# A change to a kernel

A Trainium2 kernel in raw Bass. Each change is traced through the code before it is run; then its result is given, and at the end why.

## The inputs

From the reference program:

~~~python
D_MODEL = 1024
BATCH = 1
SEQ = 256
DEPTH = 2
GRID_W = 64
CTX_LEN = 256
FOURIER_GROUPS = 4
FOURIER_GROUP_DIM = 128
FOURIER_DIM = FOURIER_GROUPS * FOURIER_GROUP_DIM
MLA_HEADS = 8
MLA_NOPE = 64
MLA_ROPE = 32
MLA_QK = MLA_NOPE + MLA_ROPE
MLA_V = 64
MLA_Q_LORA = 384
MLA_KV_LORA = 256
MLA_SCALE = MLA_QK ** -0.5
ROPE_PAIRS = MLA_ROPE // 4
ROPE_BASE = 10000.0
Q_BLOCK = 128
RWKV_HEADS = 8
RWKV_HEAD = 64
RWKV_DIM = RWKV_HEADS * RWKV_HEAD
DECAY_LORA = 64
AAA_LORA = 64
GATE_LORA = 128
RWKV_IN = 3 * RWKV_DIM + DECAY_LORA + AAA_LORA + GATE_LORA
GN_EPS = 64e-5
N_BRANCHES = 3
IN_SIZES = (FOURIER_DIM, MLA_Q_LORA, MLA_KV_LORA, MLA_ROPE, RWKV_IN, D_MODEL, D_MODEL, D_MODEL)
IN_DIM = FOURIER_DIM + MLA_Q_LORA + MLA_KV_LORA + MLA_ROPE + RWKV_IN + N_BRANCHES * D_MODEL
N_EXPERTS = 16
N_GROUPS = 4
EXPERTS_PER_GROUP = N_EXPERTS // N_GROUPS
GROUP_SCORE_TOPK = 2
TOP_K = 2
EXPERT_FF = 512
SHARED_FF = 512
NORM_EPS = 1e-6
F32 = jnp.float32
~~~

The reference program's inputs, by name, type and shape:

~~~text
x: float32 [1, 256, 1024]
c: float32 [1, 1024]
ctx: float32 [1, 256, 1024]
c_ctx: float32 [1024]
w_ada: float32 [2, 1024, 6144]
b_ada: float32 [2, 6144]
norm1_g: float32 [2, 1024]
norm2_g: float32 [2, 1024]
w_in: float32 [2, 1024, 6048]
q_norm_g: float32 [2, 384]
kv_norm_g: float32 [2, 256]
w_uq: float32 [2, 384, 768]
w_ukv: float32 [2, 256, 1024]
rwkv_mu: float32 [2, 1792]
rwkv_w0: float32 [2, 2, 512]
rwkv_w_up: float32 [2, 2, 64, 512]
rwkv_a0: float32 [2, 2, 512]
rwkv_a_up: float32 [2, 2, 64, 512]
rwkv_g_up: float32 [2, 128, 512]
rwkv_k_k: float32 [2, 512]
rwkv_k_a: float32 [2, 512]
rwkv_r_k: float32 [2, 8, 64]
rwkv_gn_g: float32 [2, 512]
rwkv_gn_b: float32 [2, 512]
w_proj_a: float32 [2, 512, 1024]
w_proj_b: float32 [2, 512, 1024]
w_proj_c: float32 [2, 512, 1024]
w_out: float32 [2, 1024, 1024]
router_w: float32 [1024, 16]
router_b: float32 [16]
exp_w_gate: float32 [2, 16, 1024, 512]
exp_w_up: float32 [2, 16, 1024, 512]
exp_w_down: float32 [2, 16, 512, 1024]
sh_w_gate: float32 [2, 1024, 512]
sh_w_up: float32 [2, 1024, 512]
sh_w_down: float32 [2, 512, 1024]
final_norm_g: float32 [1024]
~~~

## The kernel

This version passes the check below. Parts that the changes do not touch are left out, as marked.

~~~python
from contextlib import ExitStack
import math
import numpy as np
import concourse.bass as bass
from concourse import mybir
F32 = mybir.dt.float32
ALU = mybir.AluOpType
ACT = mybir.ActivationFunctionType
AX_X = mybir.AxisListType.X
P = 128
D = 1024
KD = D // P
DEPTH = 2
SEQ, CTX = 256, 256
T = SEQ + CTX
GRID_W = 64
FG, FGD = 4, 128
HEADS, NOPE, ROPE, VD = 8, 64, 32, 64
# ... lines 19 to 22 left out
RD = RH * RN
RJ = RD // P
RIN = 3 * RD + 64 + 64 + 128
RT = RIN // P
NE, NG, EPG, FF = 16, 4, 4, 512
# ... lines 28 to 31 left out
CH = 64
NCH = SEQ // CH
# ... lines 34 to 36 left out
NTAB = max(TILES)
ZEROS = 256
LEVELS = [2, 4, 8, 16, 32]
# ... lines 40 to 44 left out
VEC = {}
_n = 0
for _name, _w in (("n1", 8), ("n2", 8), ("bada", 48), ("qg", 3), ("kvg", 2), ("mu", RT), ("w0", 8), ("a0", 8),
                  ("kk", 4), ("ka", 4), ("rk", 4), ("gng", 4), ("gnb", 4)):
    VEC[_name] = _n
    _n += _w
NVEC = _n
# ... lines 52 to 59 stand in the diff
NCON = _n
NDFT = 2 * FGD + 4 * SEQ
HW = 3 * QK + 2 * NOPE
NSLOT = 3
N_ADA = 12
EARLY = 4
LATE = 2 * N_ADA - EARLY
L_SECOND = ("F", "Q", "KV", "DFT", "UKV")
L_THIRD = ("R", "K", "V", "WAG", "LORA") + tuple(f"MERGE{n}" for n in range(12)) + ("OUT0", "OUT1", "SG", "SU", "SD")
# ... lines 69 to 71 left out
LOAD = {x: n for n, x in enumerate(LOADS)}
assert all(LOAD[x, l] % NSLOT == n for l in range(DEPTH) for x, n in (("SG", 0), ("SU", 1), ("SD", 2), ("LORA", 0)))
def build(nc, xT, cT, vec, fng, rb, rw, w_ada, w_in, headw, w_ukv, lora, w_a, w_b, w_c, w_out,
# ... lines 75 to 77 left out
    with ExitStack() as ctx:
# ... lines 79 to 81 left out
        def sem(name):
            if name not in sems:
                sems[name] = ctx.enter_context(nc.semaphore(name))
            return sems[name]
        ps = ctx.enter_context(nc.psum_tensor("ps", [P, 8, 512], F32))
        X = sb("X", [P, KD, T])
# ... lines 88 to 100 left out
        total = sb("total", [P, 3, 2, RJ])
# ... lines 102 to 110 left out
        def con_(name, w=CH):
            return cons[:, CON[name]:CON[name] + w]
        ident, ones, hsum = con_("ident", P), con_("ones", P), con_("heads", P)
# ... lines 114 to 119 left out
        TOP = 7168
# ... lines 121 to 130 left out
        R, V, KK = (place(TOP + 2048 * n, 4) for n in range(3))
# ... lines 132 to 143 left out
                if taken[n] + units * 256 <= spare[n].shape[1]:
                    taken[n] += units * 256
                    return spare[n][:, taken[n] - units * 256:taken[n]]
            raise AssertionError("no room")
        def quads(x, n=1):
            x = x.rearrange("p (x j n) -> p x j n", x=n, n=CH)
            return x if n > 1 else x[:, 0]
# ... lines 151 to 157 stand in the diff
                 "Vt": [[quads(raw[d][:, 512 * p:512 * p + 256]) for d in range(2)] for p in range(2)],
                 "E3": [[ER[p][d][:, 0] for d in range(2)] for p in range(2)],
                 "Rq": [[ER[p][d][:, 1] for d in range(2)] for p in range(2)],
                 "Bt": [[quads(BK[p][d][:, 0:256]) for d in range(2)] for p in range(2)],
# ... lines 162 to 174 stand in the diff
        sets = [W2, W]
        MT_ = place(SETS, 4, D)
        YT = MT_
        HS = place(SETS + 4096, 4)
        XG, YG = place(SETS + 6144, 2, D), place(SETS + 8192, 2, D)
        XGT = place(SETS + 10240, KD, P)
        SIL, HID, HIDT = (place(SETS + 11264 + 512 * n, 1) for n in range(3))
# ... lines 182 to 192 left out
        batch_of = {n: m for m, (a, b) in enumerate(batches) for n in range(a, b)}
# ... lines 194 to 211 left out
        def handover(who, eng, ins=None):
# ... lines 213 to 231 left out
        def columns(k, d):
            s, c = k // NCH, k % NCH
            return slice((1 - s) * SEQ + (NCH - 1 - c if d else c) * CH, (1 - s) * SEQ + (NCH - 1 - c if d else c) * CH + CH)
        def streams(l, k):
            return k >= NCH or l < DEPTH - 1
        def readouts(l, k):
            return sum(streams(l_, k_) for l_ in range(DEPTH) for k_ in range(STEPS) if (l_, k_) <= (l, k))
        def states(l, k, d):
            return l * (2 * STEPS + 2) + 2 + max(0, 2 * k - 1 + d)
        def nth(N, d, per=1, n=0):
            return 2 * per * N + per * d + n + 1
        def level(N, n, d):
            return 2 * (len(LEVELS) * N + n) + d + 1
        def inverses(N, n, d):
            return 2 * ((len(LEVELS) + 1) * N + n) + d + 1
        def over_pairs(mask):
            return mask.unsqueeze(1).broadcast_to([P, RJ, mask.shape[1]])
        block = ctx.enter_context(nc.Block())
        @block.sync
        def _(sp):
# ... lines 252 to 255 left out
            def rows(ap, k):
# ... lines 257 to 270 left out
            for l in range(DEPTH):
# ... lines 272 to 310 left out
                if l == 0:
                    sp.wait_ge(sem("constants_set"), 4)
                    for at in range(0, D, ZEROS):
                        sp.dma_start(xg[:, at:at + ZEROS].rearrange("(n p) c -> p n c", p=P),
                                     zeros.unsqueeze(1).broadcast_to([P, NTAB + 1, ZEROS])).then_inc(sem("rows_zeroed"), 16)
# ... lines 316 to 345 left out
                pairs = pair_count(sp, l)
# ... lines 347 to 359 left out
        def _(pe):
            mm = nc.tensor.matmul
# ... lines 362 to 392 left out
            for l in range(DEPTH):
# ... lines 394 to 460 left out
                def rotate(i, b):
                    h = l * HEADS + 2 * i + b
                    pe.wait_ge(sem("heads_copied"), 2 * h + 2)
                    mm(ps[0:QK, 0, 0:SEQ], rot[0:QK, :], Qh[0:QK, b, 0:SEQ], start=True, stop=True)\
                        .then_inc(sem("query_turned"), 1)
                def attend(i, b, ahead):
# ... lines 467 to 471 left out
                    def scores(q):
                        k0, k1 = keys(q)
                        mm(ps[:, 3 + q % 2, k0:k1], Qh[0:QK, b, q * P:q * P + P], Kh[0:QK, b, k0:k1],
                           start=True, stop=True).then_inc(sem("scores_ready"), 1)
                    def values(q):
# ... lines 477 to 480 left out
                        for c in range(first, T // P):
                            ins = mm(ps[b * VD:b * VD + VD, 7, q * P:q * P + P],
# ... lines 483 to 487 left out
                    for q in range(n_q):
# ... lines 489 to 503 left out
                        if q:
                            values(q - 1)
                        if n is not None and n + 1 in (N_ADA, 2 * N_ADA):
                            batch_turned(batch_of[n], 2)
                    values(n_q - 1)
# ... lines 509 to 512 left out
                for o in range(RT):
                    n, j = ("R", "K", "V", "WAG")[o // 4], o % 4
# ... lines 515 to 521 left out
                for j in range(RJ):
                    pe.wait_ge(sem("key_squares"), RJ * l + j + 1)
                    mm(ps[:, j, :], hsum, B[0][:, j, :], start=True, stop=True).then_inc(sem("key_sums"), 1)
                loaded(pe, l, "LORA")
                pe.wait_ge(sem("decay_input"), 2 * (l + 1))
                for u in range(2 * RJ):
                    j, d = u // 2, u % 2
                    for half in range(2):
                        if 2 * u + half >= 4:
                            pe.wait_ge(sem("lora_gates"), 16 * l + 2 * u + half - 3)
                        mm(ps[:, 4 + (2 * u + half) % 4, :], slot(l, "LORA")[:, d * RD + j * P:d * RD + j * P + P], DA[:, half, :],
                           start=True, stop=True).then_inc(sem("lora_up"), 1)
# ... lines 534 to 597 stand in the diff
                        for d in range(2):
                            pe.wait_ge(sem("blocks"), level(N, n, d))
                            pe.wait_ge(sem("inverse"), inverses(N, n, d))
                            if n == 0:
# ... lines 602 to 608 stand in the diff
                            update(k - 1, n - 3)
# ... lines 610 to 617 stand in the diff
                        correct(k - 1)
                    levels(k)
                correct(STEPS - 1)
                for d in range(2):
                    readout(STEPS - 1, d)
                for d in range(2):
                    update(STEPS - 1, d)
                handover("pe", pe)
                for j in range(RJ):
                    pe.wait_ge(sem("bonus_input"), RJ * l + j + 1)
                    mm(ps[:, 4 * (j % 2), 0:w], hsum, TS[:, 0, 0:w], start=True, stop=True)
                    mm(ps[:, 4 * (j % 2) + 1, 0:w], hsum, Y[:, j, 0:w], start=True, stop=True)
                    mm(ps[:, 4 * (j % 2) + 2, 0:w], slot(l, "LORA")[:, 1024 + j * P:1024 + j * P + P], GX[:, 0, 0:w],
                       start=True, stop=True).then_inc(sem("head_sums"), 1)
                    pe.wait_ge(sem("centred_squares"), RJ * l + j + 1)
                    mm(ps[:, 4 * (j % 2) + 3, 0:w], hsum, TS[:, 1, 0:w], start=True, stop=True).then_inc(sem("head_vars"), 1)
                handover("pe", pe)
                o = 24 * l
                for g in range(2):
                    for b, branch in enumerate((FO, AO, Y)):
# ... lines 638 to 649 left out
                for j in range(KD):
                    if j % 4 == 0:
                        loaded(pe, l, f"OUT{j // 4}")
                    product(j, w, weights(l, f"OUT{j // 4}", 512, j % 4), lambda k: M[:, k, 0:w], KD)\
# ... lines 654 to 658 left out
                for t in range(nt):
                    for k in range(KD):
                        ins = mm(ps[:, 7, t * NE:t * NE + NE], H[:, k, t * P:t * P + P], rws[:, k, :],
# ... lines 662 to 682 left out
                for t in range(nt):
                    for q in range(t + 1):
                        mm(ps[:, 7, t * NE:t * NE + NE], cons[:, CON["before"]:CON["before"] + P] if q == t else ones,
                           rt[2][:, q * NE:q * NE + NE], start=(q == 0), stop=(q == t))
                for t in range(nt):
                    ins = mm(ps[:, 7, 128:128 + NE], ones, rt[2][:, t * NE:t * NE + NE], start=(t == 0), stop=(t == nt - 1))
# ... lines 689 to 705 left out
                pairs = pair_count(pe, l)
# ... lines 707 to 757 left out
        def _(act):
# ... lines 759 to 763 left out
            def norm(w, l=0, n=None):
                nonlocal norms
                for k in range(0, KD, 2):
                    act.activation(H[:, k, 0:w], X[:, k, 0:w], ACT.Square).then_inc(sem("squares0"), 1)
# ... lines 768 to 784 left out
            for l in range(DEPTH):
# ... lines 786 to 789 left out
                for o, out_ in enumerate(dst):
                    act.wait_ge(sem("ina_ready"), 10 * l + o + 1)
                    act.copy(out_, ps[0:out_.shape[0], o % 8, 0:out_.shape[1]]).then_inc(sem("ina_copied"), 1)
                handover("act", act, act.copy(dummy[:, 1:2], epst[:, 0:1]))
                base = sum(four[:l])
                for u, (g, q) in enumerate((g, q) for g in range(FG) for q in range(four[l] // FG)):
                    act.wait_ge(sem("fourier_ready"), base + u + 1)
                    act.copy(FO[:, g, q * SEQ:q * SEQ + SEQ], ps[:, 2 + u % 2, 0:SEQ]).then_inc(sem("fourier_out"), 1)
# ... lines 798 to 811 left out
                def copy_head(i, b):
                    act.wait_ge(sem(f"heads_made{b}"), l * (HEADS // 2) + i + 1)
                    act.copy(Qh[0:QK, b, 0:w], ps[0:QK, 0, 0:w]).then_inc(sem("heads_copied"), 1)
                    act.copy(Kh[0:NOPE, b, :], ps[0:NOPE, 1, :]).then_inc(sem("heads_copied"), 1)
                def attend(i, b, ahead):
# ... lines 817 to 826 left out
                    for q in range(n_q):
# ... lines 828 to 832 left out
                        if n is not None and n + 1 in (N_ADA, 2 * N_ADA):
                            act.wait_ge(sem("ada_cols"), batch_of[n])
                            act.wait_ge(sem("ada_rows"), n + 1)
                            act.copy(ROW[:, 0, :], ps[:, 2, :]).then_inc(sem("ada_copied"), 1)
                        k0 = 0 if q < SEQ // P else SEQ
                        act.wait_ge(sem("probs_turned"), qbase + q + 1)
                        act.copy(PT[:, q % 2, k0:T], ps[:, 5 + q % 2, k0:T]).then_inc(sem("probs_copied"), 1)
                copy_head(0, 0)
                head_rounds(attend)
                handover("act", act, act.copy(dummy[:, 1:2], epst[:, 0:1]))
                for o in range(RT):
# ... lines 844 to 848 left out
                    act.copy(PP[:, o % 2, 0:n, 1:SEQ + 1], ps[:, o % 8, 0:n * SEQ].rearrange("p (s n) -> p s n", s=n))\
                       .then_inc(sem("rin_copied"), 1)
                handover("act", act, act.copy(dummy[:, 1:2], epst[:, 0:1]))
                for j in range(RJ):
                    act.wait_ge(sem("key_sums"), RJ * l + j + 1)
                    rsqrt(B[1][:, j, :], ps[:, j, :], 1, 1).then_inc(sem("key_rstd"), 1)
                act.copy(DA[64:128, 1, :], WA[64:128, 0, :])
                act.activation(DA[0:64, 0, :], WA[0:64, 0, :], ACT.Tanh).then_inc(sem("decay_input"), 1)
                act.activation(GX[:, 0, 0:w], GX[:, 0, 0:w], ACT.Sigmoid)
                for u in range(2 * RJ):
                    j, d = u // 2, u % 2
                    for half, (out_, v) in enumerate(((LW[d][:, j, :], "w0"), (TS[:, u % 2, :], "a0"))):
                        act.wait_ge(sem("lora_up"), 16 * l + 2 * u + half + 1)
                        if half and u >= 2:
                            act.wait_ge(sem("rates_used"), 8 * l + u - 1)
                        col = VEC[v] + d * RJ + j
                        act.activation(out_, ps[:, 4 + (2 * u + half) % 4, :], ACT.Sigmoid, bias=vecs[:, l, col:col + 1])\
                           .then_inc(sem("lora_gates"), 1)
                act.preload_act_table_set("natural_log_exp_and_others")
                handover("act", act, act.copy(dummy[:, 1:2], epst[:, 0:1]))
                flat = lambda x: x.rearrange("p j n -> p (j n)")
                part = lambda d, n, x: ps[:, 4 * d + n, 256 * x:256 * x + 256]
                def log_decays(k):
                    for d in range(2):
                        if k >= 2:
                            act.wait_ge(sem("rhs"), nth(l * STEPS + k - 2, d))
                        act.copy(TWICE["E3"][k % 2][d], LW[d][:, :, columns(k, d)]).then_inc(sem("decays"), 1)
                def decays(k, d):
                    act.wait_ge(sem("cumulated"), nth(l * STEPS + k, d))
                    act.activation(flat(TWICE["Rq"][k % 2][d]), flat(ONCE["L"][d]), ACT.Exp, scale=-DECAY)\
                       .then_inc(sem("exps"), 1)
                def decays_before(k, d):
                    act.wait_ge(sem("before"), nth(l * STEPS + k, d))
                    x = flat(TWICE["E3"][k % 2][d])
                    act.activation(x, x, ACT.Exp, scale=-DECAY).then_inc(sem("exps"), 1)
                def growths(k, d):
                    x = flat(ONCE["L"][d])
                    act.wait_ge(sem("exps"), nth(l * STEPS + k, d, 3, 1))
                    act.activation(x, x, ACT.Exp, scale=DECAY).then_inc(sem("exps"), 1)
# ... lines 888 to 895 stand in the diff
                    for d in range(2):
                        act.wait_ge(sem("rhs"), nth(N, d))
                        act.activation(flat(ONCE["RHS"][d]), part(d, 3, 0), ACT.Copy, scale=-1.0).then_inc(sem("rhs_copied"), 1)
                    for d in range(2):
                        act.wait_ge(sem("u"), nth(N, d))
                        act.copy(flat(ONCE["U"][d]), part(d, 3, 1)).then_inc(sem("u_copied"), 1)
                log_decays(0)
# ... lines 903 to 906 left out
                for k in range(STEPS):
                    N = l * STEPS + k
                    more = k + 1 < STEPS
                    turns(k)
                    if k:
                        correct(k - 1)
                    for n in range(len(LEVELS)):
                        for d in range(2):
                            act.wait_ge(sem("joined"), level(N, n, d))
                            act.copy(flat(ONCE["P"][d]), part(d, 3, 0)).then_inc(sem("joined_copied"), 1)
                        if more and n == 0:
                            log_decays(k + 1)
                        if more and n == 2:
                            decays(k + 1, 0)
                        if more and n == 3:
                            decays_before(k + 1, 0)
                            growths(k + 1, 0)
                            decays(k + 1, 1)
                            decays_before(k + 1, 1)
                            growths(k + 1, 1)
                correct(STEPS - 1)
                handover("act", act, act.copy(dummy[:, 1:2], epst[:, 0:1]))
                for j in range(RJ):
                    act.wait_ge(sem("head_vars"), RJ * l + j + 1)
                    rsqrt(B[0][:, j, 0:w], ps[:, 4 * (j % 2) + 3, 0:w], RN, 2).then_inc(sem("head_rstd"), 1)
                handover("act", act, act.copy(dummy[:, 1:2], epst[:, 0:1]))
# ... lines 933 to 939 left out
                handover("act", act, act.copy(dummy[:, 1:2], epst[:, 0:1]))
                handover("act", act, act.copy(dummy[:, 1:2], epst[:, 0:1]))
# ... lines 942 to 945 left out
                for t in range(nt):
                    at = sum(nqt[:l]) + t
                    act.wait_ge(sem("tokens_turned"), at + 1)
                    for half in range(2):
                        act.copy(MT_[:, t, 512 * half:512 * half + 512], ps[:, 2 * (t % 2) + half, :])\
# ... lines 951 to 959 left out
                def copy_rows(b, count):
                    act.wait_ge(sem(f"rows_turned{b}"), count)
                    act.copy(XGT[:, 0:4, 0:tr], ps[:, 0, :].rearrange("p (k n) -> p k n", n=P)[:, :, 0:tr])\
# ... lines 963 to 966 left out
                pairs = pair_count(act, l)
# ... lines 968 to 972 left out
                with act.Fori(0, pairs) as i:
                    it = pairs_before + i
                    for b in range(2):
# ... lines 976 to 981 left out
                        act.copy(HIDT[:, 0, 0:groups * P], ps[:, 4, 0:groups * P]).then_inc(sem("hidden_copied"), 1)
                        act.wait_ge(sem("tile_half"), jt + 1)
                        act.wait_ge(sem("result_free"), jt + 1)
                        act.copy(YG[:, b, 0:(groups - 1) * 256], ps[:, 5, 0:(groups - 1) * 256]).then_inc(sem("result_copied"), 1)
                act.preload_act_table_set("natural_log_exp_and_others")
                pairs_before = pairs_before + pairs
                for b in range(2):
                    wait_apart(act, f"rows_loaded{b}", 16 * (pairs_before + (l + 1) * (2 - b)))
                handover("act", act, act.copy(dummy[:, 1:2], epst[:, 0:1]))
            norm(SEQ)
        @block.vector
        def _(dve):
# ... lines 994 to 998 left out
            def odd_squares(w):
                for k in range(1, KD, 2):
                    tt(H[:, k, 0:w], X[:, k, 0:w], X[:, k, 0:w], ALU.mult).then_inc(sem("squares1"), 1)
            def norm(w, l, n, between=None):
# ... lines 1003 to 1006 left out
                for k in range(KD):
                    tt(H[:, k, 0:w], X[:, k, 0:w], RS[:, 0, 0:w], ALU.mult).then_inc(sem("normed"), 1)
# ... lines 1009 to 1013 left out
            for l in range(DEPTH):
# ... lines 1015 to 1080 left out
                def attend(i, b, ahead):
# ... lines 1082 to 1104 left out
                    half = slice(b * VD, b * VD + VD)
                    dve.tensor_copy(AO[half, i, 0:w], ps[half, 7, 0:w])\
# ... lines 1107 to 1113 left out
                for o in range(RT):
                    dst = [R, K1, V][o // 4][:, o % 4, :] if o < 12 else (WA, GX)[o - 12][:, 0, :]
# ... lines 1116 to 1127 left out
                for j in range(RJ):
                    link(ts(KK[:, j, :], K1[:, j, :], vec_("kk", j), None, ALU.mult))
                    tt(B[0][:, j, :], KK[:, j, :], KK[:, j, :], ALU.mult).then_inc(sem("key_squares"), 1)
                for j in range(RJ):
                    dve.wait_ge(sem("key_rstd"), RJ * l + j + 1)
                    link(tt(KK[:, j, :], KK[:, j, :], B[1][:, j, :], ALU.mult))
                for u in range(2 * RJ):
# ... lines 1135 to 1141 left out
                flat = lambda x: x.rearrange("p j n -> p (j n)")
                half = lambda d, n, x: ps[:, 4 * d + n, 256 * x:256 * x + 256].rearrange("p (j n) -> p j n", n=CH)
                def cumulate(k, d):
                    N, p = l * STEPS + k, k % 2
                    lw, L, first = TWICE["E3"][p][d], ONCE["L"][d], TWICE["Rq"][p][d]
                    dve.wait_ge(sem("decays"), nth(N, d))
                    if N:
                        dve.wait_ge(sem("keys"), nth(N - 1, d))
                    if k >= 2 and streams(l, k - 2):
                        dve.wait_ge(sem("readout"), 2 * readouts(l, k - 2) - 1 + d)
                    if d == 0:
                        dve.tensor_tensor_scan(flat(L), con_("reset", RJ * CH), flat(lw), 0.0,
                                               ALU.mult, ALU.add).then_inc(sem("cumulated"), 1)
                    else:
                        link(dve.tensor_tensor_scan(flat(first), con_("reset", RJ * CH), flat(lw), 0.0,
                                                    ALU.mult, ALU.add))
                        link(tt(L, lw, first, ALU.subtract))
                        tt(L, L, first[:, :, CH - 1:CH].broadcast_to([P, RJ, CH]), ALU.add)\
                            .then_inc(sem("cumulated"), 1)
                def totals(k, d):
                    N, p = l * STEPS + k, k % 2
                    end = CH - 1 if d == 0 else 0
                    dve.wait_ge(sem("exps"), nth(N, d, 3))
                    dve.tensor_copy(total[:, k % 3, d, :].unsqueeze(2), TWICE["Rq"][p][d][:, :, end:end + 1])\
                       .then_inc(sem("totals"), 1)
                def operands(k, d):
# ... lines 1168 to 1191 stand in the diff
                    if k:
                        dve.wait_ge(sem("rhs"), nth(N - 1, d))
                    tt(ONCE["Gak"][d], half(d, 1, 0), over_pairs(con_(f"strict{d}")), ALU.mult).then_inc(sem("masked"), 1)
                def grow(k, n, d):
                    N, p = l * STEPS + k, k % 2
                    dve.wait_ge(sem("grown"), level(N, n, d))
                    if n < len(LEVELS) - 1:
                        both = XX[p][d].rearrange("p x j n -> p (x j n)")
                        tt(both, both, ps[:, 4 * d + 2, :], ALU.add).then_inc(sem("inverse"), 1)
                    else:
                        tt(TWICE["XT"][p][d], TWICE["XT"][p][d], half(d, 2, p), ALU.add).then_inc(sem("inverse"), 1)
                def read(k, d):
                    if streams(l, k):
                        dve.wait_ge(sem("readout"), 2 * readouts(l, k) - 1 + d)
                        y = Y[:, :, columns(k, d)]
                        link(tt(y, y, half(d, 1, 0), ALU.add))
                        dve.nop().then_inc(sem("read"), 1)
                def update(k, d):
                    N, p = l * STEPS + k, k % 2
                    state = ONCE["S"][d]
                    dve.wait_ge(sem("step"), nth(N, d))
                    link(tt(state, state, half(d, 0, 0), ALU.add))
                    tt(state, state, total[:, k % 3, d, :].unsqueeze(2).broadcast_to([P, RJ, CH]), ALU.mult)\
# ... lines 1215 to 1221 left out
                for k in range(STEPS):
# ... lines 1223 to 1227 left out
                    for n in range(len(LEVELS)):
# ... lines 1229 to 1260 left out
                for j in range(RJ):
                    bank = 4 * (j % 2)
                    dve.wait_ge(sem("head_sums"), RJ * l + j + 1)
# ... lines 1264 to 1269 left out
                    dve.wait_ge(sem("head_rstd"), RJ * l + j + 1)
# ... lines 1271 to 1300 left out
                wide = lambda x, n, q: x[:, 0:n].unsqueeze(2).broadcast_to([P, n, q])
                prio = cons[:, CON["prio"]:CON["prio"] + NE]
# ... lines 1303 to 1369 left out
                link(tt(rt[5][:, 0:NTAB // 2], over_.rearrange("p (n b) -> p n b", b=2)[:, :, 0],
                        upto[:, NE - 1:NE].broadcast_to([P, NTAB // 2]), ALU.is_lt))
# ... lines 1372 to 1374 left out
                for j in range(KD):
                    dve.wait_ge(sem("down_ready"), KD * l + j + 1)
                    for s in range(nt // 2):
                        x = X[:, j, s * SEQ:s * SEQ + SEQ]
# ... lines 1379 to 1387 left out
                pairs = pair_count(dve, l)
                copy_rows(0, pairs_before + l + 2)
                with dve.Fori(0, pairs) as i:
# ... lines 1391 to 1399 left out
                for t in range(nt):
# ... lines 1401 to 1406 left out
                    for k in range(KD):
                        x = X[:, k, t * P:t * P + P]
# ... lines 1409 to 1411 left out
                pairs_before = pairs_before + pairs
            odd_squares(SEQ)
            dve.wait_ge(sem("rstd"), 2 * DEPTH + 1)
            for k in range(KD):
                ins = stt(H[:, k, 0:SEQ], X[:, k, 0:SEQ], fngs[:, k:k + 1], RS[:, 0, 0:SEQ], ALU.mult, ALU.mult)
# ... lines 1417 to 1419 left out
        def _(pool):
            tt = pool.tensor_tensor
            over = lambda: handover("pool", pool, pool.memset(dummy[:, 2:3], 0.0))
            for n, eps in enumerate((EPS, 1e-12, GN_EPS)):
                pool.memset(epst[:, n:n + 1], eps).then_inc(sem("constants_set"), 1)
            pool.memset(zeros, 0.0).then_inc(sem("constants_set"), 1)
            for n, (name, count) in enumerate((
# ... lines 1427 to 1432 left out
            for l in range(DEPTH):
# ... lines 1434 to 1436 left out
                    ins = pool.memset(PP[:, :, :, col:col + 1], 0.0)
                ins.then_inc(sem("rin_padded"), 1)
                over()
                pool.memset(Y[:, :, :], 0.0)
                for d in range(2):
                    pool.memset(ONCE["S"][d], 0.0).then_inc(sem("state"), 1)
# ... lines 1443 to 1455 stand in the diff
                def decays_before(k, d):
                    N = l * STEPS + k
                    pool.wait_ge(sem("cumulated"), nth(N, d))
                    x = TWICE["E3"][k % 2][d]
                    tt(x, ONCE["L"][d], x, ALU.subtract).then_inc(sem("before"), 1)
                def queries(k, d):
                    if not streams(l, k):
                        return
                    N = l * STEPS + k
                    pool.wait_ge(sem("totals"), nth(N, d))
                    pool.wait_ge(sem("exps"), nth(N, d, 3))
                    x = TWICE["Rq"][k % 2][d]
                    tt(x, R[:, :, columns(k, d)], x, ALU.mult).then_inc(sem("queries"), 1)
                for d in range(2):
                    decays_before(0, d)
                for d in range(2):
                    queries(0, d)
                for k in range(STEPS):
                    more = k + 1 < STEPS
                    for n in range(len(LEVELS)):
# ... lines 1476 to 1479 left out
                    if more:
                        decays_before(k + 1, 1)
                        for d in range(2):
                            queries(k + 1, d)
# ... lines 1484 to 1499 left out
                pairs = pair_count(pool, l)
                with pool.Fori(0, pairs) as i:
# ... lines 1502 to 1522 left out
                pairs_before = pairs_before + pairs
            over()
def constants():
    con = np.zeros((P, NCON), np.float64)
    def put(name, a):
        con[0:a.shape[0], CON[name]:CON[name] + a.shape[1]] = a
    part = np.arange(P)
    put("ident", np.eye(P))
    put("ones", np.ones((P, P)))
    put("groups", part[:, None] % 32 == np.arange(32)[None])
    put("heads", (part[:, None] // RN == part[None] // RN) * 1.0)
    rot = np.zeros((QK, QK))
    half = ROPE // 4
    for axis in range(2):
        for n in range(half):
            first = NOPE + axis * 2 * half + n
            rot[first + half, first] = -1.0
            rot[first, first + half] = 1.0
    put("rot", rot)
    a, b = np.arange(P)[:, None] % CH, np.arange(CH)[None]
    put("minus0", -1.0 * (a < b))
    put("minus1", -1.0 * (a > b))
    put("incl0", a <= b)
    put("incl1", a >= b)
    put("strict0", a < b)
    put("strict1", a > b)
    def level(n):
        return (a // (2 * n) == b // (2 * n)) & (a // n != b // n)
# ... lines 1551 to 1557 stand in the diff
    put("before", part[:, None] < part[None])
    put("over", np.tile(np.arange(NTAB) - NE, (P, 1)))
    put("first", np.tile(np.arange(NTAB) * (np.arange(NTAB) < NE), (P, 1)))
    put("nth", np.tile(np.arange(NE), (P, 1)))
    put("prio", np.tile(np.arange(NE, 0, -1.0), (P, 1)))
    t = np.arange(SEQ)
    inv = (10000.0 ** (-np.arange(half, dtype=np.float32) / np.float32(half))).astype(np.float32)
    ang = np.stack([t // GRID_W, t % GRID_W], -1).astype(np.float32)[..., None] * inv
# ... lines 1566 to 1574 left out
def kernel(**inputs):
# ... lines 1576 to 1579 left out
    def cols(x):
# ... lines 1581 to 1583 left out
    xT = cols(tok).transpose(0, 2, 1).reshape(P, KD * T)
    cT = cols(np.stack([a["c"][0], a["c_ctx"]])).transpose(0, 2, 1).reshape(P, KD * 2)
# ... lines 1586 to 1588 left out
    vec = np.concatenate([cols(x) for x in parts], 2).reshape(P, L * NVEC)
# ... lines 1590 to 1593 left out
    arrays = dict(
        xT=xT, cT=cT, vec=vec, fng=cols(a["final_norm_g"]), rb=np.tile(a["router_b"][None], (P, 1)),
# ... lines 1596 to 1609 left out
~~~

## The check

Each version is built for the chip and then run in the instruction-level simulator with its race detector on. The run must end, and the outputs must be finite and agree with the reference within bounds. A version can fail by a data race, a semaphore race, a deadlock, NaN or inf, wrong values, a read of memory that it has not written, or a refusal by the build. The simulator fills memory that was never written with NaN and refuses most reads of bytes that still belong to an earlier tile.

## Change 1, to the kernel above

~~~diff
--- before.py
+++ after.py
@@ -52,8 +52,8 @@
 CON = {}
 _n = 0
 for _name, _w in (("ident", P), ("ones", P), ("groups", 32), ("heads", P), ("rot", P), ("minus0", CH), ("minus1", CH),
-                  ("incl0", CH), ("incl1", CH), ("strict0", CH), ("strict1", CH), ("pair0", CH), ("pair1", CH), ("eye", CH),
-                  ("lev1", CH), *((f"lev{b}", CH) for b in LEVELS), ("reset", RJ * CH), ("prio", NE),
+                  ("incl0", CH), ("incl1", CH), ("strict0", CH), ("strict1", CH), ("pair0", CH), ("pair1", CH), ("pair2", CH), ("eye", CH),
+                  *((f"lev{b}", CH) for b in LEVELS), ("reset", RJ * CH), ("prio", NE),
                   ("before", P), ("over", NTAB), ("first", NTAB), ("nth", NE), ("cos", SEQ), ("sin", SEQ)):
     CON[_name] = _n
     _n += _w
@@ -151,7 +151,6 @@
         inv = [piece(3) for d in range(2)]
         raw = [piece(3) for d in range(2)]
         XX = [[quads(inv[d][:, 256 * p:256 * p + 512], 2) for d in range(2)] for p in range(2)]
-        MV = [[raw[d][:, 256 * p:256 * p + 512] for d in range(2)] for p in range(2)]
         ER = [[quads(piece(2), 2) for d in range(2)] for p in range(2)]
         BK = [[piece(2) for d in range(2)] for p in range(2)]
         TWICE = {"XT": [[quads(inv[d][:, 512 * p:512 * p + 256]) for d in range(2)] for p in range(2)],
@@ -162,13 +161,12 @@
                  "Kt": [[quads(BK[p][d][:, 256:512]) for d in range(2)] for p in range(2)]}
         for name in ("Grb", "Grk"):
             TWICE[name] = [[quads(piece(1)) for d in range(2)] for p in range(2)]
-        ONCE = {"X": [quads(inv[d][:, 256:512]) for d in range(2)], "M": [quads(raw[d][:, 256:512]) for d in range(2)],
+        ONCE = {"X": [quads(inv[d][:, 256:512]) for d in range(2)], "P": [quads(raw[d][:, 256:512]) for d in range(2)],
                 "L": [quads(piece(1, (3,))) for d in range(2)]}
-        ONCE["P"] = ONCE["M"]
-        for name in ("bE2", "bKk", "MT", "Gak", "RHS", "S"):
+        for name in ("bE2", "bKk", "MT", "Gak", "RHS", "S", "BT0", "BT1"):
             ONCE[name] = [quads(piece(1)) for d in range(2)]
         ONCE["U"] = ONCE["RHS"]
-        BTS = [ONCE[name] for name in ("bE2", "bKk", "bE2", "bKk", "MT")]
+        BTS = [ONCE[name] for name in ("BT0", "BT1", "BT0", "BT1", "MT")]
         M, SG = place(TOP, 8), place(TOP + 4096, 2)
         TM = place(TOP + 5120, 1)
         W2 = work[:, 0:SETS].rearrange("p (s n) -> p s n", s=NSLOT)
@@ -534,64 +532,72 @@
                 handover("pe", pe)
                 def part(d, n, x):
                     return ps[:, 4 * d + n, 256 * x:256 * x + 256].rearrange("p (j n) -> p j n", n=CH)
-                def heads(out, *terms):
+                def heads(signal, *products):
                     for j in range(RJ):
-                        for n, (lhs, rhs) in enumerate(terms):
-                            for h in range(2):
-                                hh = slice(CH * h, CH * h + CH)
-                                ins = mm(out[hh, j], lhs[hh, j, :], rhs[hh, j], start=(n == 0), stop=(n == len(terms) - 1))
-                    return ins
+                        for n in range(len(products[0]) - 1):
+                            for out, *terms in products:
+                                lhs, rhs, held, made = terms[n]
+                                for h in range(2):
+                                    rows, cols = (slice(CH * (h ^ x), CH * (h ^ x) + CH) for x in (held, made))
+                                    ins = mm(out[cols, j], lhs[rows, j, :], rhs[rows, j], start=(n == 0),
+                                             stop=(n == len(terms) - 1))
+                                if signal and j == RJ - 1 and n == len(terms) - 1:
+                                    ins.then_inc(sem(signal), 1)
                 eye = con_("eye").unsqueeze(1).broadcast_to([P, RJ, CH])
+                both = range(2)
                 def gather(k):
                     N, p = l * STEPS + k, k % 2
                     wide = 2 if streams(l, k) else 1
-                    for d in range(2):
+                    for d in both:
                         pe.wait_ge(sem("keys"), nth(N, d))
                         if N:
                             pe.wait_ge(sem("inverse"), inverses(N - 1, 5, d))
-                        heads(part(d, 2, 1 - p), (TWICE["E3"][p][d], ONCE["bE2"][d]))
-                        heads(part(d, 2, p), (V[:, :, columns(k, d)], eye))
-                        heads(part(d, 3, 0), (ONCE["bE2"][d], eye))
-                        heads(part(d, 3, 1), (ONCE["bKk"][d], eye)).then_inc(sem("grams"), 1)
-                        if streams(l, k):
-                            pe.wait_ge(sem("queries"), 2 * readouts(l, k) - 1 + d)
+                    heads(None, *((part(d, 2, 1 - p), (TWICE["E3"][p][d], ONCE["bE2"][d], 0, d)) for d in both))
+                    heads("coupled", *((part(d, 2, p), (ONCE["bE2"][d], TWICE["E3"][p][d], 0, d)) for d in both))
+                    for d in both:
                         if k >= 2:
                             pe.wait_ge(sem("state"), states(l, k - 1, d))
                         if N:
                             pe.wait_ge(sem("masked"), nth(N - 1, d))
                         if k >= 2 and streams(l, k - 2):
                             pe.wait_ge(sem("read"), 2 * readouts(l, k - 2) - 1 + d)
-                        for n, name in enumerate(("bE2", "bKk")):
-                            heads(ps[:, 4 * d + n, 0:256 * wide].rearrange("p (x j n) -> p j x n", x=wide, n=CH),
-                                  (ONCE[name][d], ER[p][d][:, 0:wide].rearrange("p x j n -> p j x n")))\
-                                .then_inc(sem("grams"), 1)
+                    for d in both:
+                        heads(None, (part(d, 0, 0), (V[:, :, columns(k, d)], eye, 0, 0)))
+                        heads(None, (part(d, 3, 0), (ONCE["bE2"][d], eye, 0, 0)))
+                        heads("turns", (part(d, 3, 1), (ONCE["bKk"][d], eye, 0, 0)))
+                    for d in both:
+                        if streams(l, k):
+                            pe.wait_ge(sem("queries"), 2 * readouts(l, k) - 1 + d)
+                            heads(None, (part(d, 0, 1), (ONCE["bE2"][d], TWICE["Rq"][p][d], 0, 0)))
+                        heads("grams", (ps[:, 4 * d + 1, 0:256 * wide].rearrange("p (x j n) -> p j x n", x=wide, n=CH),
+                                        (ONCE["bKk"][d], ER[p][d][:, 0:wide].rearrange("p x j n -> p j x n"), 0, 0)))
                 def correct(k):
                     N, p = l * STEPS + k, k % 2
-                    for d in range(2):
+                    for d in both:
                         pe.wait_ge(sem("state"), states(l, k, d))
                         pe.wait_ge(sem("masked"), nth(N, d))
                         if k + 1 < STEPS:
                             pe.wait_ge(sem("turned"), nth(N + 1, d, 2, 1))
-                        heads(part(d, 3, 0), (TWICE["E3"][p][d], ONCE["S"][d]), (ONCE["Gak"][d], TWICE["Vt"][p][d]))\
-                            .then_inc(sem("rhs"), 1)
-                    for d in range(2):
+                    heads("rhs", *((part(d, 3, 0), (TWICE["E3"][p][d], ONCE["S"][d], 0, d),
+                                    (ONCE["Gak"][d], TWICE["Vt"][p][d], 0, d)) for d in both))
+                    for d in both:
                         pe.wait_ge(sem("rhs_copied"), nth(N, d))
                         pe.wait_ge(sem("inverse"), inverses(N, 5, d))
-                        heads(part(d, 3, 1), (TWICE["XT"][p][d], ONCE["RHS"][d])).then_inc(sem("u"), 1)
+                    heads("u", *((part(d, 3, 1), (TWICE["XT"][p][d], ONCE["RHS"][d], d, 0)) for d in both))
                 def readout(k, d):
                     N, p = l * STEPS + k, k % 2
                     pe.wait_ge(sem("u_copied"), nth(N, d))
                     if k + 1 < STEPS:
                         pe.wait_ge(sem("masked"), nth(N + 1, d))
-                    heads(part(d, 1, 0), (ONCE["S"][d], TWICE["Rq"][p][d]), (ONCE["U"][d], TWICE["Grb"][p][d]),
-                          (TWICE["Vt"][p][d], TWICE["Grk"][p][d])).then_inc(sem("readout"), 1)
+                    heads("readout", (part(d, 1, 0), (ONCE["S"][d], TWICE["Rq"][p][d], 0, 0),
+                                      (ONCE["U"][d], TWICE["Grb"][p][d], 0, 0), (TWICE["Vt"][p][d], TWICE["Grk"][p][d], 0, 0)))
                 def update(k, d):
                     N, p = l * STEPS + k, k % 2
                     pe.wait_ge(sem("u_copied"), nth(N, d))
                     if k + 1 < STEPS:
                         pe.wait_ge(sem("masked"), nth(N + 1, d))
-                    heads(part(d, 0, 0), (TWICE["Bt"][p][d], ONCE["U"][d]), (TWICE["Kt"][p][d], TWICE["Vt"][p][d]))\
-                        .then_inc(sem("step"), 1)
+                    heads("step", (part(d, 0, 0), (TWICE["Bt"][p][d], ONCE["U"][d], 0, 0),
+                                   (TWICE["Kt"][p][d], TWICE["Vt"][p][d], 0, 0)))
                 def levels(k):
                     N, p = l * STEPS + k, k % 2
                     for n in range(len(LEVELS)):
@@ -602,7 +608,7 @@
                                 pe.wait_ge(sem("turned"), nth(N, d, 2, 1))
                                 if k:
                                     pe.wait_ge(sem("u_copied"), nth(N - 1, d))
-                            heads(part(d, 3, 0), (BTS[n][d], ONCE["X"][d])).then_inc(sem("joined"), 1)
+                            heads("joined", (part(d, 3, 0), (BTS[n][d], ONCE["X"][d], d, d)))
                         if k and n in (1, 2) and streams(l, k - 1):
                             readout(k - 1, n - 1)
                         if k and n in (3, 4):
@@ -610,8 +616,8 @@
                         for d in range(2):
                             pe.wait_ge(sem("joined_copied"), level(N, n, d))
                             if n < len(LEVELS) - 1:
-                                heads(part(d, 2, 1 - p), (TWICE["XT"][p][d], ONCE["P"][d]))
-                            heads(part(d, 2, p), (ONCE["P"][d], TWICE["XT"][p][d])).then_inc(sem("grown"), 1)
+                                heads(None, (part(d, 2, 1 - p), (TWICE["XT"][p][d], ONCE["P"][d], d, d)))
+                            heads("grown", (part(d, 2, p), (ONCE["P"][d], TWICE["XT"][p][d], d, d)))
                 for k in range(STEPS):
                     gather(k)
                     if k:
@@ -888,8 +894,8 @@
                 def turns(k):
                     N, p = l * STEPS + k, k % 2
                     for d in range(2):
-                        act.wait_ge(sem("grams"), nth(N, d, 3))
-                        act.copy(MV[p][d], ps[:, 4 * d + 2, :]).then_inc(sem("turned"), 1)
+                        act.wait_ge(sem("turns"), nth(N, d))
+                        act.copy(flat(TWICE["Vt"][p][d]), part(d, 0, 0)).then_inc(sem("turned"), 1)
                         act.copy(BK[p][d], ps[:, 4 * d + 3, :]).then_inc(sem("turned"), 1)
                 def correct(k):
                     N = l * STEPS + k
@@ -1168,24 +1174,22 @@
                     N, p = l * STEPS + k, k % 2
                     dve.wait_ge(sem("exps"), nth(N, d, 3, 2))
                     if k:
-                        dve.wait_ge(sem("joined"), level(N - 1, 3, d))
+                        dve.wait_ge(sem("grams"), nth(N - 1, d))
                     tt(TWICE["E3"][p][d], KK[:, :, columns(k, d)], TWICE["E3"][p][d], ALU.mult)
                     tt(ONCE["bKk"][d], KDs[d][:, :, columns(k, d)], ONCE["L"][d], ALU.mult)
                     tt(ONCE["bE2"][d], B[d][:, :, columns(k, d)], ONCE["L"][d], ALU.mult).then_inc(sem("keys"), 1)
                 def begin(k, d):
                     N, p = l * STEPS + k, k % 2
-                    mt, x, xt = ONCE["MT"][d], ONCE["X"][d], TWICE["XT"][p][d]
-                    dve.wait_ge(sem("grams"), nth(N, d, 3, 1))
-                    tt(mt, half(d, 0, 0), over_pairs(con_(f"minus{d}")), ALU.mult).then_inc(sem("coupling"), 1)
-                    dve.wait_ge(sem("turned"), nth(N, d, 2))
-                    link(tt(x, ONCE["M"][d], over_pairs(con_(f"pair{d}")), ALU.mult))
-                    dve.wait_ge(sem("coupling"), nth(N, d))
-                    link(tt(xt, mt, over_pairs(con_("lev1")), ALU.mult))
+                    dve.wait_ge(sem("coupled"), nth(N, d))
+                    tt(ONCE["MT"][d], half(d, 2, p), over_pairs(con_(f"minus{d}")), ALU.mult).then_inc(sem("coupling"), 1)
+                    pairs = con_("pair0" if p != d else "pair1", 2 * CH).rearrange("p (x n) -> p x n", x=2)
+                    link(tt(XX[p][d], ps[:, 4 * d + 2, :].rearrange("p (x j n) -> p x j n", x=2, n=CH),
+                            pairs.unsqueeze(2).broadcast_to([P, 2, RJ, CH]), ALU.mult))
                     eye = con_("eye").unsqueeze(1).unsqueeze(1).broadcast_to([P, 2, RJ, CH])
                     tt(XX[p][d], XX[p][d], eye, ALU.add).then_inc(sem("inverse"), 1)
                 def masks(k, d):
                     N, p = l * STEPS + k, k % 2
-                    dve.wait_ge(sem("grams"), nth(N, d, 3, 2))
+                    dve.wait_ge(sem("grams"), nth(N, d))
                     if streams(l, k):
                         tt(TWICE["Grb"][p][d], half(d, 0, 1), over_pairs(con_(f"incl{d}")), ALU.mult)
                         tt(TWICE["Grk"][p][d], half(d, 1, 1), over_pairs(con_(f"incl{d}")), ALU.mult)
@@ -1443,13 +1447,10 @@
                 over()
                 def blocks(k, n, d):
                     N = l * STEPS + k
-                    if n == 0:
+                    if n < 2:
                         pool.wait_ge(sem("coupling"), nth(N, d))
-                    elif n == 1:
-                        pool.wait_ge(sem("grams"), nth(N, d, 3, 2))
                     else:
                         pool.wait_ge(sem("joined"), level(N, n - 2, d))
-                        pool.wait_ge(sem("inverse"), inverses(N, 0, d))
                     if n == len(LEVELS) - 1:
                         pool.wait_ge(sem("blocks"), level(N, n - 1, d))
                     tt(BTS[n][d], ONCE["MT"][d], over_pairs(con_(f"lev{LEVELS[n]}")), ALU.mult).then_inc(sem("blocks"), 1)
@@ -1551,7 +1552,7 @@
     put("pair0", -1.0 * ((a > b) & level(1)))
     put("pair1", -1.0 * ((a < b) & level(1)))
     put("eye", a == b)
-    put("lev1", level(1))
+    put("pair2", -1.0 * ((a > b) & level(1)))
     for n in LEVELS:
         put(f"lev{n}", level(n))
     put("reset", np.tile((np.arange(RJ * CH) % CH != 0) * 1.0, (P, 1)))
~~~

### Trace

1. Hunks, in order.
- Constants: `pair2` is added and `lev1` dropped; both are CH wide, so `NCON` is unchanged.
- Buffers: `MV` and `M` go. `P` takes raw[256:512], and new `BT0`/`BT1` replace `bE2`/`bKk` in `BTS`.
- PE: `heads` gets `held`/`made` half swaps and interleaves products. `gather` signals `coupled`, `turns` and `grams`, one each per d. V is transposed into bank 4d half 0 instead of bank 4d+2.
- PE levels: `joined` and `grown` use (d, d).
- ACT `turns`: waits `turns`, then copies bank 4d half 0 to `Vt` and bank 4d+3 to `BK`.
- DVE: `operands` waits `grams`, `begin` waits `coupled`, and `masks` waits `grams` with one per d.
- Pool: `blocks` waits only `coupling` for n<2 and drops its inverse wait.
- Table: `lev1` becomes `pair2`.

2. Do the swapped halves agree? For d=1, h=0, `coupled` reads rows 0-63 (held 0) and writes partitions 64-127 (made 1). So MT, X and XT hold head 0 in the upper half. `joined` and `grown` use (1,1), with rows and outputs both swapped. `rhs` is (0,1), giving a swapped RHS. `u` is (d,0): it reads XT and RHS swapped and writes U straight. `readout` and `update` use (0,0). The masks depend on `part % CH`, the same in both halves. Consistent.

3. Pair masks: XT lies in half p and X in half 1-p. d=0,p=0 starts at `pair1`: XT a<b, X a>b (`pair2`). d=0,p=1 starts at `pair0`: X a>b, XT a<b. d=1,p=0 starts at `pair0`: XT a>b, X a<b. d=1,p=1 starts at `pair1`: X a<b, XT a>b. All four fit. `unsqueeze(2)` on [P,2,CH] broadcasts to [P,2,4,64], the shape of `XX[p][d]`. Only one tensor input is in PSUM.

4. Accumulation with interleaved products: in `rhs`, d=0 writes bank 3 and d=1 bank 7. For each j, n=0 starts and n=1 adds before the next j starts. A start clears bits for its bank and quadrants only, and earlier j groups there are finished. No partial sum is lost.

5. Could different row tiles meet in one bank and quadrant? For d=1, crossed matmuls fill bank 6 in `gather`, where straight `grown` ones wrote before. `pe.wait_ge(sem("inverse"), inverses(N - 1, 5, d))` separates them. In bank 7, straight `turns` and crossed `rhs` are separated by `turned` at 4N'+2d+2, for N'=N+1. Crossed `u` and straight `joined` are separated by `u_copied`. Those pairs are closed by those waits.

6. Semaphore values: `coupled`, `turns`, `grams` and `rhs` each rise d=0 then d=1, so nth(N,d)=2N+d+1 gives 1,2 at N=0 and 3,4 at N=1. `heads` increments only at j=3 on the last term, after that product's h=1. When `streams` is false, `grams` still rises. No cycle appears: `correct(k-1)` needs `turned` of k, which needs only `turns`, issued before it.

7. `operands` at k overwrites `bE2`/`bKk` after `grams` of N-1. That is the last matmul of that d's gather, and `BTS` no longer aliases these buffers. The dropped `joined` wait is not needed for them.

8. Pool: BT0 at n=2 waits `joined` level 0 and BT1 at n=3 waits level 1. Across steps, `coupling` follows `coupled`, which follows the last inverse of N-1. MT at n=4 is rewritten in place. DVE `begin` no longer reads MT, so its only other reader is Pool itself, under the `blocks` wait. The removed `inverse` wait covered nothing left.

9. Vt/BK slots: readers of p at k-2 sit in `levels(k-1)`, ahead of `turns` on the PE. Bytes of bank 4d half 0: `update(k-2)` is covered by `state` states(l,k-1,d). `update(k-1)` comes after `correct(k-1)`, which waits for `turned`. The bytes are ordered.

10. Bank 4d as a bank: is the new ACT read ordered against the PE's next write there? `turns` is raised after V went to `part(d, 0, 0)`. ACT then runs `act.copy(flat(TWICE["Vt"][p][d]), part(d, 0, 0))`, reading columns 0-255 of bank 0 (d=0) or bank 4 (d=1). The PE goes on to `pe.wait_ge(sem("queries"), ...)` and writes `part(d, 0, 1)`, columns 256-511 of the same bank, on all quadrants.

11. Does `queries` imply the copy? Pool's `queries` waits `totals` and `exps`, both made from decays before this step's `turns`. At k=0, N=0, Pool can raise it before any V is transposed. No PE wait on `turned` stands between: the first is in `correct`, after the whole gather, and at k=0 in `levels`. Nothing orders the pair. The Trainium skill's PSUM page says a TensorE write and a ScalarE read of one bank and quadrant collide even at disjoint columns, and asks for guards by bank and quadrant.

12. How wide is the window? For d=0 the PE has 24 matmuls of d=1 between, so ACT may often finish first; for d=1 there are d=0's `queries` and `grams` products. That is timing, not order. Previously ACT read banks 4d+2 and 4d+3 while the PE wrote 4d and 4d+1, so the placement is new. The old kernel's `joined` wait on `u_copied`, for the other half of bank 4d+3, guards whole banks.

13. A second pair: DVE `masks` reads `half(d, 0, 1)` after `grams`, with no wait on `turned`, beside the same ACT read of bank 4d. This too is unordered, read against read.

14. Space: four more 256-word pieces come from `spare`, whose sizes are left out, so no sum can be formed. Legality: crossed tiles start at 0 or 64 on rows and columns, and each operand pair shares its rows.

15. Weighing: arithmetic, byte orders and counts hold. The main fault is the PE write to bank 4d half 1 against ACT's `Vt` copy from half 0, met first in step k=0 whenever `streams` holds (layer 1 skips the first NCH steps). Forecast: a PSUM bank conflict. The doubt is whether the check flags it when the modelled timings do not overlap.

Verdict before the run: it fails with a data race (chance of passing: 36 in 100).

### Result

The version failed with a data race.

~~~text
PsumBankConflict: PSUM bank conflict (core 0): PE WRITE(ps) and the earlier Activation READ(ps) both use PSUM bank 0, partitions 0-31, and nothing orders them: the earlier instruction is Activation instruction #193 and engine PE is only synchronized with Activation instructions through #192.
Prior Instruction I-12490 : ACT TensorCopy wait:S[turns]>=1 out=[dt.float32@memory_set+39424:[[41216, 128], [1, 256]]] in=[dt.float32@ps_set:[[4096, 128], [1, 256]]]  update:S[turned]++1
Current Instruction I-1467 :  PE Matmult wait:S[queries]>=1 out=[dt.float32@ps_set+256:[[4096, 64], [1, 64]]] in=[dt.float32@memory_set+256:[[41216, 64], [1, 64]], dt.float32@memory_set+6656:[[41216, 64], [1, 64]]] start_tensor_calc=True stop_tensor_calc=True tile_size=(64, 64) tile_position=(0, 0) 
  Fil
~~~

## Trying a fix

Steps 10 and 11 found this fault. ACT's `Vt` copy waits `S[turns]>=1` and reads bank 0 from `ps_set`; the PE's d=0 write at `ps_set+256`, waiting only `S[queries]>=1`, is the `part(d, 0, 1)` product. PE knows ACT through #192, while the copy is #193. The message is cut after `Fil`.

~~~diff
--- before.py
+++ after.py
@@ -569,4 +569,5 @@
                         if streams(l, k):
                             pe.wait_ge(sem("queries"), 2 * readouts(l, k) - 1 + d)
+                            pe.wait_ge(sem("turned"), nth(N, d, 2))
                             heads(None, (part(d, 0, 1), (ONCE["bE2"][d], TWICE["Rq"][p][d], 0, 0)))
                         heads("grams", (ps[:, 4 * d + 1, 0:256 * wide].rearrange("p (x j n) -> p j x n", x=wide, n=CH),
~~~

`nth(N, d, 2)` is 4N+2d+1, exactly the `Vt` copy of d, so the write to bank 4d now follows its read. `grams` carries that order to DVE `masks`, which closes step 13's pair. ACT needs only `turns`, raised for both d earlier, so no cycle appears; later `turned` increments follow the counted ones on ACT. A further conflict or wrong value, hidden because the run stopped early, is the main remaining risk. Chance of passing: 80 in 100.

The patched version passed the check.

The run confirms that the `turned` wait orders the reported pair and that no further fault shows, though the patched version was not run on a chip. It cures the fault: PE waits for exactly the `Vt` copy of that d, and only where `streams` holds. It gives up the overlap of that copy with the `queries` product. The same wait above `if streams(l, k):` would also serve, with order that steps without a readout do not need.

## Why change 1 failed

The rule is in the Trainium skill's PSUM page: a TensorE write and a ScalarE read are to be ordered by bank and quadrant, even at disjoint columns. Before the change V went to `part(d, 2, p)`, and PE next wrote that bank in `grown`, behind `joined_copied`, which follows ACT's copy. A chip is exposed too: by the same page, colliding reads mostly give wrong data. Whether the timings overlap there is not run.

The trace in hindsight. The forecast was right, by the true cause. Steps 10 and 11 decided it.

Step 8 is false: "so its only other reader is Pool itself". `BTS[4]` is `MT`, so PE's `joined` at n=4 reads it too; the next `begin` follows that by `coupled`, later in PE order. Step 9 puts all readers of slot p at k-2 in `levels(k-1)`, but `rhs` in `correct(k-2)` reads `Vt` too; it is still ahead of `turns` in PE order.

Recounted and sound: 24 matmuls in step 12 (3 products, 4 j, 2 h), 4N'+2d+2, four pieces.

The doubt in step 15 is settled: the checker flags a missing order. No run reported step 13's DVE pair, and the calls of `masks` stand in left-out lines, so whether an earlier DVE wait already ordered that pair is not shown; in the patched version `grams` comes after the `turned` wait in PE order, so `masks` reads bank 4d after the `Vt` copy. Step 14's space sum rested on left-out lines; the build reached simulation.

To carry over. When a change moves a PSUM result into another bank, or another half of one, check that the engine that evacuates it is ordered against every access by another engine to the same bank and quadrants, since disjoint columns do not keep two engines apart.
